# A change to a kernel

A Trainium2 kernel in Tile. Each change is traced through the code before it is run; then its result is given, and at the end why.

## The inputs

From the reference program:

~~~python
D_MODEL = 1024
BATCH = 1
SEQ = 2048
DEPTH = 1
GRID_W = 64
CTX_LEN = 256
N_MIXERS = 2
N_A_LAYERS = (DEPTH + N_MIXERS - 1) // N_MIXERS
N_B_LAYERS = DEPTH // N_MIXERS
EPS = 1e-6
HG_EXPAND = 128
HG_HEADS = D_MODEL // HG_EXPAND
HG_DK = HG_EXPAND
HG_DV = D_MODEL // HG_HEADS
HG_F = HG_HEADS * HG_DK
CHUNK = 64
D_RNN = D_MODEL
LRU_BLOCKS = 4
LRU_BW = D_RNN // LRU_BLOCKS
LRU_CONV_W = 4
LRU_C = 8.0
D_FF = 2816
FFN_CONV_W = 3
kernel_name = "hybrid_hgrn2_rglru_convffn_prefix_dit"
_drawn_inputs = setup_inputs
def setup_inputs(seed: int = 0) -> dict:
    key = jax.random.key(seed)
    ks = iter(jax.random.split(key, 32))
    nrm = lambda shape, s: jax.random.normal(next(ks), shape, jnp.float32) * s
    D = D_MODEL
    a0 = jax.random.uniform(next(ks), (N_B_LAYERS, 2, D_RNN), jnp.float32, 0.9, 0.999)
    sig = a0 ** (1.0 / LRU_C)
    lam = jnp.log(sig) - jnp.log1p(-sig)
    return {
        "x": nrm((BATCH, SEQ, D), 1.0),
        "c": nrm((BATCH, D), 1.0),
        "ctx": nrm((BATCH, CTX_LEN, D), 1.0),
        "c_ctx": nrm((D,), 1.0),
        "w_ada": nrm((DEPTH, D, 6 * D), D ** -0.5),
        "b_ada": nrm((DEPTH, 6 * D), 0.02),
        "norm_g": 1.0 + nrm((DEPTH, 2, D), 0.02),
        "hg_w_in": nrm((N_A_LAYERS, D, 5 * D), D ** -0.5),
        "hg_lb_logits": nrm((N_A_LAYERS + 1, 2, HG_F), 0.1),
        "hg_gnorm": 1.0 + nrm((N_A_LAYERS, HG_DV), 0.02),
        "hg_w_out": nrm((N_A_LAYERS, D, D), D ** -0.5),
        "lru_w_in": nrm((N_B_LAYERS, D, 2 * D_RNN), D ** -0.5),
        "lru_conv_w": nrm((N_B_LAYERS, LRU_CONV_W, D_RNN), LRU_CONV_W ** -0.5),
        "lru_conv_b": nrm((N_B_LAYERS, D_RNN), 0.02),
        "lru_wa": nrm((N_B_LAYERS, 2, LRU_BLOCKS, LRU_BW, LRU_BW), LRU_BW ** -0.5),
        "lru_ba": nrm((N_B_LAYERS, 2, D_RNN), 0.02),
        "lru_wx": nrm((N_B_LAYERS, 2, LRU_BLOCKS, LRU_BW, LRU_BW), LRU_BW ** -0.5),
        "lru_bx": nrm((N_B_LAYERS, 2, D_RNN), 0.02),
        "lru_lambda": lam,
        "lru_w_out": nrm((N_B_LAYERS, D_RNN, D), D_RNN ** -0.5),
        "ffn_w_up": nrm((DEPTH, D, 2 * D_FF), D ** -0.5),
        "ffn_conv_w": nrm((DEPTH, FFN_CONV_W, 2 * D_FF), FFN_CONV_W ** -0.5),
        "ffn_conv_b": nrm((DEPTH, 2 * D_FF), 0.02),
        "ffn_w_down": nrm((DEPTH, D_FF, D), D_FF ** -0.5),
        "final_g": 1.0 + nrm((D,), 0.02),
    }
def setup_inputs(seed=0):
    import zlib
    import numpy as np
    out = dict(_drawn_inputs(seed))
    spreads = {}
    factors = {'ctx': 8.0,
     'c_ctx': 6.804,
     'norm_g': 3.368,
     'hg_lb_logits': 8.0,
     'hg_gnorm': 4.748,
     'ffn_conv_b': 5.261,
     'final_g': 2.82}
    for name, (base, spread) in spreads.items():
        noise = np.random.default_rng([zlib.crc32(name.encode()), seed]).standard_normal(out[name].shape)
        drawn = base * np.exp(spread * noise) if base else spread * noise
        out[name] = __import__('jax').numpy.asarray(drawn.astype(out[name].dtype))
    for name, factor in factors.items():
        out[name] = (out[name] * factor).astype(out[name].dtype)
    return out
~~~

## The kernel

This version passes the check below. Parts that the changes do not touch are left out, as marked.

~~~python
import numpy as np
from contextlib import ExitStack
import concourse.bass as bass
import concourse.tile as tile
import concourse.bacc as bacc
from concourse import mybir
from concourse.bass_utils import run_bass_kernel_spmd
F32 = mybir.dt.float32
F32R = mybir.dt.float32r
BF16 = mybir.dt.bfloat16
U32 = mybir.dt.uint32
AF = mybir.ActivationFunctionType
OP = mybir.AluOpType
AX = mybir.AxisListType
PSUM = bass.MemoryType.PSUM
DRAM = bass.MemoryType.DRAM
D = 1024
T = 2048
TC = 256
NH = 8
KT = 8
NT = T // 128
FF = 2816
NFF = FF // 128
EPS = 1e-6
HALF = T // 2
HT = NT // 2
HJ = HT // 2
V_C, V_CC, V_NG, V_LB, V_GN, V_BA, V_N = 0, 8, 16, 32, 64, 65, 113
V_CW, V_CB = 0, 132
V_CN = 176
GROUPS = (
# ... lines 33 to 35 left out
UN = 384
NSC = 3
NS = 12
SEG = 33
def body(ctx, tc, a, out):
    nc = tc.nc
    pe, act, dve, pool, sp = nc.tensor, nc.scalar, nc.vector, nc.gpsimd, nc.sync
    cst = ctx.enter_context(tc.tile_pool(name="cst", bufs=1))
    dr = ctx.enter_context(tc.tile_pool(name="dr", bufs=1, space=DRAM))
    m_rows = [dr.tile([1, D], F32, name=f"m_row{i}") for i in range(4)]
    stash = [dr.tile([128, 2, NH, 2, 128], F32, name=f"stash{i}") for i in range(NT)]
    lat_d = [dr.tile([128, D], F32, name=f"lat{i}") for i in range(NT)]
    vec = cst.tile([128, V_N], F32, name="vec")
    sp.dma_start(vec, a["vecs"])
    ident = cst.tile([128, 128], F32, name="ident")
# ... lines 51 to 53 left out
    def small(name, shape=(128, 8), dt=F32):
        return cst.tile(list(shape), dt, name=name)
    mhalf = small("mhalf")
    pool.memset(mhalf, -0.5)
    def rms_scale(dst, ss, n, width):
        dve.tensor_scalar(dst, ss, 1.0 / width, EPS, OP.mult, OP.add)
        pool.tensor_tensor(dst, dst, mhalf[:, 0:n], OP.pow)
    def split(h, l, src):
        act.activation(h, src, AF.Copy)
        dve.tensor_tensor(l, src, h.bitcast(F32), OP.subtract)
# ... lines 64 to 69 left out
    def pool_(stack, name, bufs=1, **kw):
        return stack.enter_context(tc.tile_pool(name=name, bufs=bufs, reuse_waits="tile", **kw))
    def is_late(h, t):
        return h == NH - 1 and t == NT - 1
    def normalize(xt, junk, stp, on_act=False):
        ss = stp.tile([128, 1], F32, name="ss", tag="ss", bufs=2)
        rs = stp.tile([128, 1], F32, name="rs", tag="rs", bufs=2)
        act.activation(junk, xt, AF.Square, accum_out=ss)
        rms_scale(rs, ss, 1, D)
        if on_act:
            act.activation(xt, xt, AF.Copy, scale=rs)
        else:
            dve.tensor_scalar(xt, xt, rs, None, OP.mult)
    def transpose_mod(xt, hm, g, psp, A, B, tag, bufs, on_act):
        tp = psp.tile([128, 4, 128], F32, name="tp", tag=tag, bufs=bufs)
# ... lines 85 to 98 left out
    Sf = hp.tile([128, NH, 128], F32, name="Sf", tag="Sf", bufs=1)
    Sb = hp.tile([128, NH, 128], F32, name="Sb", tag="Sb", bufs=1)
# ... lines 101 to 105 left out
    PLACE = {("h", 0): 0, ("l", 0): 1, ("h", 1): 2, ("l", 1): 3, ("l", 2): 4, ("h", 2): 5}
    parts = {}
    def place(i, shape, dt, name):
        return (hq if i == 5 else hp).tile(shape, dt, name=name, tag=f"place{i}", bufs=1)
    def part(v, u):
        if (v, u) not in parts:
            parts[v, u] = place(PLACE[v, u], [128, KT, UN], F32R, f"h{v}{u}")
        return parts[v, u]
    def x_tile(p, t, bufs=1, xt=None):
        if xt is None:
            xt = p.tile([128, D], F32, name="xt", tag="xt", bufs=bufs)
        src, r = (a["x"], t) if t >= 0 else (a["ctx"], t + 2)
        sp.dma_start(xt, src[r * 128:(r + 1) * 128])
        return xt
    def put_split(hm, u, i, ks=slice(None)):
        c = slice(i * 128, (i + 1) * 128)
        split(part("h", u)[:, ks, c], part("l", u)[:, ks, c], hm[:, ks])
    def load_w(h, ty, wh, wl, p=rawp, tag="raw", bufs=2):
        raw = p.tile([128, D], F32, name="raw", tag=tag, bufs=bufs)
        sp.dma_start(raw, a["w_in"][h, ty])
        split(wh, wl, raw.rearrange("p (k n) -> p k n", k=KT))
    def load_feat(h, **kw):
        feat = []
        for ty in (2, 1):
            wh = wp.tile([128, KT, 128], F32R, name="wh", tag="wh")
            wl = wp.tile([128, KT, 128], F32R, name="wl", tag="wl")
            load_w(h, ty, wh, wl, **kw)
            feat.append((wh, wl))
        vh = wp.tile([128, KT, 384], F32R, name="vh", tag="vh", bufs=1)
        vl = wp.tile([128, KT, 384], F32R, name="vl", tag="vl", bufs=1)
        load_w(h, 0, vh[:, :, 256:], vl[:, :, 256:], **kw)
        return feat, vh, vl
    def load_vg(h, w, **kw):
        for i in range(2):
            c = slice(i * 128, (i + 1) * 128)
            load_w(h, 3 + i, w[1][:, :, c], w[2][:, :, c], **kw)
    with ExitStack() as c0:
# ... lines 143 to 147 left out
        mps = [p0s.tile([2, 512], F32, name=f"mps{n}") for n in range(4)]
        staged = [v[:, i] for p, n in ((2, 3), (5, 3), (4, 1))
                  for v in [place(p, [128, n, D], F32, "x0")] for i in range(n)]
        def early_x(j):
            xt = x_tile(None, first[j], xt=staged[j])
            junk = p0.tile([128, D], F32, name="junk", tag="hm", bufs=3)
            normalize(xt, junk, p0)
        first = [t for u in GROUPS[0] for t in u]
        for k in range(KT):
            for i in range(2):
                wt = p0.tile([128, D], F32, name="wada", tag="wada", bufs=13)
                (sp if i else act).dma_start(
                    wt, a["w_ada"][k * 128:(k + 1) * 128, i * D:(i + 1) * D])
                for n in range(2):
                    pe.matmul(mps[2 * i + n], silv[:, k, :], wt[:, n * 512:(n + 1) * 512],
                              start=k == 0, stop=k == KT - 1)
            if 3 <= k < 6:
                early_x(k - 3)
        head0 = load_feat(0, p=p0, tag="wada", bufs=13)
        m2 = [rawp.tile([2, 2, 512], F32, name="m2", tag="raw") for _ in range(2)]
        for n in range(4):
            ada_done = act.activation(m2[n // 2][:, n % 2], mps[n], AF.Copy)
        m2f = [m.rearrange("p a b -> p (a b)") for m in m2]
        mt = p0s.tile([128, 16, 2], F32, name="mt")
        for j in range(16):
            pe.transpose(mt[:, j, :], m2f[j // 8][:, j % 8 * 128:(j % 8 + 1) * 128],
                         ident[0:2, 0:2])
        for i in (1, 0):
# ... lines 176 to 178 left out
        hms = [p0.tile([128, KT, 128], F32, name="hm", tag="hm", bufs=3) for _ in range(3)]
        for g in range(2):
            ks = slice(g * 4, g * 4 + 4)
            for j, hm in enumerate(hms):
                m = 0 if first[j] >= 0 else 1
                transpose_mod(staged[j], hm, g, p0s, A1[m], B1[m], "tr", 3, (g + j) % 2)
                put_split(hm, 0, j, ks)
# ... lines 186 to 190 left out
        mx = p0.tile([128, 16], F32, name="mx")
        e2 = p0.tile([128, 2, 16], F32, name="e2")
        eb = p0.tile([128, 32], F32, name="eb")
        pool.memset(eb, float(np.e))
        dve.tensor_tensor(mx, l0, l1, OP.max)
        dve.tensor_tensor(e2[:, 0], l0, mx, OP.subtract)
        dve.tensor_tensor(e2[:, 1], l1, mx, OP.subtract)
        e2f = e2.rearrange("p a b -> p (a b)")
        pool.tensor_tensor(e2f, eb, e2f, OP.pow)
        dve.tensor_tensor(mx, e2[:, 0], e2[:, 1], OP.add)
        dve.reciprocal(mx, mx)
        dve.tensor_tensor(lb, e2[:, 0], mx, OP.mult)
        dve.tensor_tensor(oml, e2[:, 1], mx, OP.mult)
    def gate_row(g, i, bias_col, p=rawp):
        sp.dma_start(g, m_rows[i].to_broadcast([128, D]))
        b = p.tile([128, D], F32, name="raw", tag="raw")
        sp.dma_start(b, a["b_ada"][:, bias_col:bias_col + D].to_broadcast([128, D]))
        dve.tensor_tensor(g, g, b, OP.add)
    wos = {}
    def w_out_part(v, k):
        if (v, k) not in wos:
            if k < 6:
                keys = [(v, k // 3 * 3 + i) for i in range(3)]
                p = PLACE[v, k // 3]
            else:
                keys = [("h", 6), ("h", 7), ("l", 6)]
                p = 4
            w = place(p, [128, 3, D], F32R, "wo")
            wos.update({key: w[:, i] for i, key in enumerate(keys)})
        return wos[v, k]
    rest_of_wo = []
    def mixer_scan():
        gp = pool_(c1, "gp", side="right")
        xp = pool_(c1, "xp", side="right")
        ps = pool_(c1, "ps", space=PSUM)
        def in_block(m, blk):
            n = 128 // blk
            pool.affine_select(out=m, in_=m, pattern=[[-blk, n], [0, blk]],
                               compare_op=OP.is_ge, fill=0.0, base=0, channel_multiplier=1)
            pool.affine_select(out=m, in_=m, pattern=[[blk, n], [0, blk]],
                               compare_op=OP.is_ge, fill=0.0, base=blk - 1, channel_multiplier=-1)
        def mask(name):
            m = fix.tile([128, 4, 32], F32, name=name)
            pool.memset(m, 1.0)
            return m
        mf, mb, mx = mask("mf"), mask("mb"), mask("mx")
        in_block(mb, 32)
        in_block(mx.rearrange("p (a c) b -> p a (c b)", c=2), 64)
        dve.tensor_tensor(mx, mx, mb, OP.subtract)
        in_block(mf, 32)
        for m, s in ((mf, 1), (mb, -1)):
            pool.affine_select(out=m, in_=m, pattern=[[32 * s, 4], [s, 32]],
                               compare_op=OP.is_ge, fill=0.0, base=0, channel_multiplier=-s)
        mfu, mbu, mxu = [m.rearrange("p a b -> p (a b)").bitcast(U32) for m in (mf, mb, mx)]
        d1 = fix.tile([128, NS, SEG], BF16, name="d1")
        pool.memset(d1, 0.0)
        pool.memset(d1[:, :, 0:1], 1.0)
        Fs = [fix.tile([128, 2, NS, SEG], F32, name=f"F{i}") for i in range(2)]
        ABs = [[fix.tile([128, 128], F32, name=f"AB{i}{d}") for d in range(2)] for i in range(2)]
        TBs = [fix.tile([128, 4, NSC, 4], F32, name=f"TB{i}") for i in range(2)]
        TXs = [fix.tile([128, 2, NSC, 4], F32, name=f"TX{i}") for i in range(2)]
# ... lines 252 to 258 left out
        def make_h(u, i, t, xt=None):
            got = [xt]
            def load():
                got[0] = x_tile(xp, t, 2)
                junk = xp.tile([128, D], F32, name="junk", tag="junk")
                normalize(got[0], junk, xp, on_act=True)
            hms = []
            def put(g):
                if g == 0:
                    hms.append(xp.tile([128, KT, 128], F32, name="hm", tag="hm", bufs=2))
                m = 0 if t >= 0 else 1
                transpose_mod(got[0], hms[0], g, ps, A1[m], B1[m], "tr", 1, g)
                put_split(hms[0], u, i, slice(g * 4, g * 4 + 4))
            puts = [lambda: put(0), lambda: put(1)]
            return puts if xt is not None else [load] + puts
        def with_h(todo, puts, loads):
            a0, a1, b0, a2, b1, b2 = todo
            (p0, q0), (p1, q1), (p2, q2) = puts
            l0, l1, l2 = [[f] if f else [] for f in loads]
            return ([a0, p0, a1, q0] + l0 + [b0, p1, a2, q1] + l1 + [b1, p2, b2, q2] + l2)
        def mm3(o, sh, sl, mh, ml, tick=None):
            for k in range(KT):
                pe.matmul(o, sh[:, k], mh[:, k], start=k == 0, stop=False)
                pe.matmul(o, sh[:, k], ml[:, k], start=False, stop=False)
                pe.matmul(o, sl[:, k], mh[:, k], start=False, stop=k == KT - 1)
                if tick:
                    tick()
        def unit(h, w, u, tiles, todo, fine=False):
            feat, wvh, wvl = w
            s0 = sum(t < 0 for t in tiles)
            g0 = 4 * s0
            lat = slice(g0, NS)
            nq = UN - 32 * g0
            vh, vl = part("h", u), part("l", u)
            slot = count["F"] % 2
            count["F"] += 1
            F = Fs[slot]
            n_todo = len(todo)
            def fill(m=1):
                if fine and m < n_todo:
                    return
                done[0] += m
                while todo and (n_todo - len(todo)) * 6 < done[0] * n_todo:
                    todo.pop(0)()
            def tick():
                ticks[0] += 1
                while todo and (n_todo - len(todo)) * ticks[1] < ticks[0] * n_todo:
                    todo.pop(0)()
            done = [0]
# ... lines 308 to 310 left out
            for d in range(2):
                z = ps.tile([128, UN], F32, name="z", tag="pj", bufs=3)
# ... lines 313 to 319 left out
            v = gp.tile([128, NSC, 128], F32, name="v", tag="v", bufs=2)
            sts, qts = {}, {}
            def values(s, n):
                z = ps.tile([128, n], F32, name="z", tag="pj", bufs=3)
                c = slice(s * 128, (s + 1) * 128)
                mm3(z, vh[:, :, c], vl[:, :, c], wvh[:, :, 0:n], wvl[:, :, 0:n], tick)
                if n > 256:
                    qt = gp.tile([128, 128], F32, name="qt", tag="at", bufs=2)
                    act.activation(qt, z[:, 256:], AF.Copy)
                    qts[s] = qt
                act.activation(v[:, s], z[:, 0:128], AF.Copy)
                st = late
                if not is_late(h, tiles[s]):
                    st = gp.tile([128, 3, 128], F32, name="st", tag="st", bufs=4)
# ... lines 334 to 336 left out
            q = gp.tile([128, nq], F32, name="q", tag="q", bufs=2)
            if s0:
                qz = ps.tile([128, nq], F32, name="qz", tag="tr")
                for s in range(s0, NSC):
                    values(s, 384)
                    fill(1)
                    pe.transpose(qz[:, (s - s0) * 128:(s - s0 + 1) * 128], qts[s], ident)
                fill(1)
            else:
                qz = ps.tile([128, nq], F32, name="z", tag="pj", bufs=3)
# ... lines 347 to 351 left out
            S = gp.tile([128, 2, NS, SEG], F32, name="S", tag="S")
# ... lines 353 to 356 left out
            ke = gp.tile([128, 2, NS, 32], F32, name="ke", tag="ke", bufs=2)
            dve.tensor_tensor(ke[:, 0], S[:, 0, :, 0:32], S[:, 0, :, 1:SEG], OP.subtract)
            dve.tensor_tensor(ke[:, 1, :, 31::-1], S[:, 1, :, 0:32], S[:, 1, :, 1:SEG],
                              OP.subtract)
            for d in range(2):
                Fr = F[:, d, lat].rearrange("p c t -> p (c t)")[:, ::-1]
                dr_ = d1[:, lat].rearrange("p c t -> p (c t)")[:, ::-1]
                dve.tensor_tensor_scan(Fr, Fr, dr_, 1.0, OP.mult, OP.max)
            rt = gp.tile([128, 2, NS], F32, name="rt", tag="rt", bufs=2)
            dve.reciprocal(rt[:, :, lat], S[:, :, lat, 32])
            qp = gp.tile([128, 2, NS, 32], F32, name="qp", tag="qp", bufs=2)
            qv = q.rearrange("p (c t) -> p c t", t=32)
            dve.tensor_tensor(qp[:, 0, lat], qv, F[:, 0, lat, 1:SEG], OP.mult)
            dve.tensor_tensor(qp[:, 1, lat], qv, F[:, 1, lat, 32:0:-1], OP.mult)
            tot = S[:, :, :, 32].rearrange("p d (s g) -> p d s g", g=4)
            TB, TX = TBs[slot], TXs[slot]
            sd = gp.tile([128, 2, NSC], F32, name="sd", tag="sd", bufs=2)
# ... lines 374 to 385 left out
            pool.tensor_copy(TX[:, 1, :, 3], tot[:, 0, :, 2])
            def scaled(dst, src, w):
                w = w[..., None].to_broadcast(list(w.shape) + [32])
                dve.tensor_tensor(dst, src, w, OP.mult)
            def seg(x):
                return x.rearrange("p (s g) t -> p s g t", g=4)[:, s0:]
            TBf = TB.rearrange("p r s g -> p r (s g)")
            kd = gp.tile([128, 2, NS, 32], F32, name="kd", tag="kd")
            scaled(kd, ke, TBf[:, 0:4:3])
            qe = gp.tile([128, 2, NS, 32], F32, name="qe", tag="qe", bufs=2)
            scaled(qe[:, :, lat], qp[:, :, lat], rt[:, :, lat])
            qi = gp.tile([128, 2, NS, 32], F32, name="qi", tag="qi", bufs=2)
            scaled(qi[:, :, lat], qp[:, :, lat], TBf[:, 1:3, lat])
            qm = gp.tile([128, NSC, 4, 32], F32, name="qm", tag="qm", bufs=2)
            km = gp.tile([128, NSC, 4, 32], F32, name="km", tag="km", bufs=2)
            scaled(qm[:, s0:, 0:2], seg(qp[:, 0])[:, :, 0:2], TX[:, 0, s0:, 0:2])
            scaled(qm[:, s0:, 2:4], seg(qp[:, 1])[:, :, 2:4], TX[:, 0, s0:, 2:4])
            scaled(km[:, s0:, 0:2], seg(ke[:, 1])[:, :, 0:2], TX[:, 1, s0:, 0:2])
            scaled(km[:, s0:, 2:4], seg(ke[:, 0])[:, :, 2:4], TX[:, 1, s0:, 2:4])
            kx = gp.tile([128, NS, 32], F32, name="kx", tag="kx", bufs=2)
            act.activation(kx[:, g0::2], ke[:, 1, g0::2], AF.Copy)
            act.activation(kx[:, g0 + 1::2], ke[:, 0, g0 + 1::2], AF.Copy)
            if s0:
                z = ps.tile([128, s0, 128], F32, name="z", tag="pj", bufs=3)
                mm3(z, wvh[:, :, 0:128], wvl[:, :, 0:128], vh[:, :, 0:s0 * 128],
                    vl[:, :, 0:s0 * 128])
                vt = gp.tile([128, s0, 128], F32, name="vt", tag="kt", bufs=3)
                act.activation(vt, z, AF.Copy)
                z = ps.tile([128, s0, 128], F32, name="z", tag="pj", bufs=3)
                for s in range(s0):
                    pe.transpose(z[:, s], vt[:, s], ident)
                act.activation(v[:, 0:s0], z, AF.Copy)
            else:
                for s in range(NSC):
# ... lines 420 to 423 left out
            def part_a(s):
                g4 = slice(4 * s, 4 * s + 4)
                tr = ps.tile([128, 2, 128], F32, name="tr", tag="tr")
                for d in range(2):
                    pe.transpose(tr[:, d], kd[:, d, g4], ident)
                kt = gp.tile([128, 2, 128], F32, name="kt", tag="kt", bufs=3)
                act.activation(kt, tr, AF.Copy)
                kts[s] = kt
                if s < s0:
                    return
                sc = ps.tile([128, 4, 128], F32, name="sc", tag="sc", bufs=2)
                pe.matmul(sc[:, 0], ke[:, 0, g4], qe[:, 0, g4], start=True, stop=True)
                pe.matmul(sc[:, 1], ke[:, 1, g4], qe[:, 1, g4], start=True, stop=True)
                c0 = qp[:, 0, 4 * s]
                qx = bass.AP(tensor=c0.tensor, offset=c0.offset,
                             ap=[list(c0.ap[0]), [64, 2], [(NS + 1) * 32, 2], [1, 32]])
                pe.matmul(sc[:, 2], kx[:, g4], qx, start=True, stop=True)
                pe.matmul(sc[:, 3], km[:, s], qm[:, s], start=True, stop=True)
                at = gp.tile([128, 128], F32, name="at", tag="at", bufs=2)
                af, ab = ABs[count["A"] % 2]
                count["A"] += 1
                act.activation(af[0:64, 64:128], sc[0:64, 3, 64:128], AF.Copy)
                act.activation(af[64:128, 0:64], sc[64:128, 3, 0:64], AF.Copy)
                dve.copy_predicated(af, mxu, sc[:, 2])
                dve.copy_predicated(af, mbu, sc[:, 0])
                dve.copy_predicated(ab, mfu, sc[:, 1])
                dve.tensor_tensor(at, af, ab, OP.add)
                ats[s] = at
            def part_b(s):
                g4 = slice(4 * s, 4 * s + 4)
                kt = kts[s]
                kv = ps.tile([128, 2, 128], F32, name="kv", tag="kv")
                for d in range(2):
                    pe.matmul(kv[:, d], kt[:, d], v[:, s], start=True, stop=True)
                if s < s0:
                    kb = gp.tile([128, 3, 128], F32, name="kb", tag="st", bufs=4)
                    act.activation(kb[:, 0], kv[:, 0], AF.Copy)
                    kvb.append(kb[:, 0])
                    if s == 0:
# ... lines 463 to 470 left out
                o = ps.tile([128, 128], F32, name="o", tag="o")
                pe.matmul(o, qi[:, 1, g4], Sf[:, h], start=True, stop=False)
                pe.matmul(o, ats[s], v[:, s], start=False, stop=True)
                act.activation(st[:, 0], o, AF.Copy)
                act.activation(st[:, 2], kv[:, 0], AF.Copy)
                dve.scalar_tensor_tensor(Sf[:, h], Sf[:, h], sd[:, 1, s:s + 1], kv[:, 1],
                                         OP.mult, OP.add)
                t = tiles[s]
                if is_late(h, t):
                    pool.tensor_copy(st[:, 3], qi[:, 0, g4].rearrange("p g t -> p (g t)"))
                    return
                last = h == NH - 1 and t > NT - 4
                q_ = act if last else sp
                q_.dma_start(stash[t][:, 1, h], st[:, 0:2])
                q_.dma_start(stash[t][:, 0, h, 0], st[:, 2])
                sp.dma_start(stash[t][:, 0, h, 1], qi[:, 0, g4].rearrange("p g t -> p (g t)"))
            order = ((part_a, 0), (part_a, 1), (part_b, 0), (part_a, 2), (part_b, 1), (part_b, 2))
            return [lambda f=f, s=s: f(s) for f, s in order]
        ones = small("ones", (128, 1))
        pool.memset(ones, 1.0)
        def ada_rest():
            for i in range(4):
                acc = xp.tile([128, D], F32, name="acc", tag="xt", bufs=2)
                c = (2 + i) * D
                for k in range(KT):
                    raw = rawp.tile([128, D], F32, name="raw", tag="raw")
# ... lines 497 to 503 left out
                row = rawp.tile([1, D], F32, name="row", tag="raw")
                for n in range(2):
                    z = ps.tile([1, 512], F32, name="z", tag="pj", bufs=3)
                    pe.matmul(z, ones, acc[:, n * 512:(n + 1) * 512], start=True, stop=True)
                    act.activation(row[:, n * 512:(n + 1) * 512], z, AF.Copy)
                sp.dma_start(m_rows[i], row)
                yield
        def gate1():
            g1 = xp.tile([128, D], F32, name="g1", tag="junk")
            gate_row(g1, 0, 2 * D)
            g1s.append(g1)
        def out_weight(k):
            raw = rawp.tile([128, D], F32, name="raw", tag="raw")
            sp.dma_start(raw, a["w_out"][k * 128:(k + 1) * 128, :])
            dve.scalar_tensor_tensor(raw, raw, vec[:, V_GN:V_GN + 1], g1s[0], OP.mult, OP.mult)
            if k < KT - 1:
                split(w_out_part("h", k), w_out_part("l", k), raw)
            else:
                act.activation(w_out_part("h", k), raw, AF.Copy)
                rest_of_wo.append(raw)
        g1s = []
        rest = ada_rest()
        todo = [f for j in range(3, 6) for f in make_h(1, j - 3, first[j], staged[j])]
        steps, fine = 0, True
        third = [make_h(2, i, t, None if i else staged[6]) for i, t in enumerate(GROUPS[0][2])]
        new = [make_h(u, i, t) for u, tiles in enumerate(GROUPS[1]) for i, t in enumerate(tiles)]
        for g, units in enumerate(GROUPS):
            for h in range(NH):
                if g == h == 0:
                    w = head0
                else:
                    w = load_feat(h)
                    load_vg(h, w)
                for u, tiles in enumerate(units):
                    todo, fine = list(unit(h, w, u, tiles, todo, fine)), False
                    if h > 0 and steps < 16 * (g + 1):
# ... lines 540 to 563 left out
    def mrow_T(i):
        return m_rows[i].rearrange("o (k p) -> p (o k)", p=128)
# ... lines 566 to 570 left out
    RIGHT = ("B11", "T2", "T1", "T3", "B21", "B22", "T4")
    EARLY = ("B11", "B21", "B22")
    LEFT = {"B11": "A11", "T2": "S2", "T1": "S1", "T3": "S3", "B21": "A12", "B22": "S4", "T4": "A22"}
    RH = [128, HJ, 2, 4, 128]
    rhs_d = [{n: dr.tile(RH, F32, name=f"rhs{h}{n}") for n in RIGHT} for h in range(2)]
    NC = NFF // 2
    m_d = [[dr.tile([128, NC, HT, 128], F32, name=f"m{i}{k}") for k in range(2)] for i in range(2)]
    t_d = [[dr.tile([128, 512], F32, name=f"t{i}{c}") for c in range(NC)] for i in range(2)]
    h2s = ctx.enter_context(ExitStack())
    h2p = pool_(h2s, "h2p", side="right")
    rhs = {n: h2p.tile(RH, F32R, name=f"r{n}", tag=f"r{n}", bufs=1) for n in EARLY}
    conv = h2p.tile([128, V_CN + 96], F32, name="conv")
    UW = HALF + 4
    def u_tile(p, which):
        return p.tile([128, UW], F32, name=f"u{which}", tag=f"u{which}", bufs=2)
    def cols(u, odd):
        return u[:, 1:1 + HALF].rearrange("p (j o n) -> p j o n", o=2, n=128)[:, :, odd]
    def acc_mm(o, w, r, start):
        for k in range(4):
            pe.matmul(o, w[:, 0, k], r[:, :, 0, k], start=start and k == 0, stop=False,
                      skip_group_check=True)
            pe.matmul(o, w[:, 0, k], r[:, :, 1, k], start=False, stop=False, skip_group_check=True)
            pe.matmul(o, w[:, 1, k], r[:, :, 0, k], start=False, stop=k == 3, skip_group_check=True)
    def split_w(p, src, tag, bufs):
        w = p.tile([128, 2, 4, 128], F32R, name="w", tag=tag, bufs=bufs)
        split(w[:, 0], w[:, 1], src)
        return w
    fq = ctx.enter_context(ExitStack())
    qp = pool_(fq, "qp", side="right")
    PLACE_Q = {"T1": "ghl", "T2": "kq"}
    ogs2 = qp.tile([128, 2, NH, 2, 128], F32, name="og", tag="og", bufs=1)
    ghl2 = qp.tile([128, 2, 2, KT, 128], F32R, name="ghl", tag="ghl", bufs=1)
    kqs2 = qp.tile([128, 2, NH, 2, 128], F32, name="kq", tag="kq", bufs=1)
    raws = {}
    def raw_up(b):
        if not raws:
            raws["tile"] = qp.tile([128, 4, 2, 4, 128], F32, name="raw", tag="og", bufs=1)
            raws["n"] = 0
        r = raws["tile"][:, raws["n"] % 4]
        raws["n"] += 1
        sp.dma_start(r.rearrange("p i k n -> p (i k n)"), a["w_up"][b])
        return r
    def rhs_tile(n):
        if n in EARLY:
            return h2p.tile(RH, F32R, name=f"r{n}", tag=f"r{n}", bufs=1)
        if n in PLACE_Q:
            return qp.tile(RH, F32R, name=f"r{n}", tag=PLACE_Q[n], bufs=1)
        return rp.tile(RH, F32R, name=f"r{n}", tag=f"r{n}", bufs=1)
    def load_rhs(half, n):
        if half == 0 or n not in EARLY:
            rhs[n] = rhs_tile(n)
            sp.dma_start(rhs[n].bitcast(F32), rhs_d[half][n])
    class Pair:
        def __init__(self, half, c):
            self.half, self.c, self.w = half, c, {}
        def load(self):
            self.raw = [raw_up(b) for b in (self.c, NFF + self.c)]
            self.src = {"A11": self.raw[0][:, 0], "A12": self.raw[0][:, 1]}
        def sums(self, eng, s1, s2):
            (a11, a12), (a21, a22) = [[r[:, i] for i in range(2)] for r in self.raw]
            eng.tensor_tensor(s1, a21, a22, OP.add)
            eng.tensor_tensor(s2, s1, a11, OP.subtract)
            self.src = {"A11": a11, "A12": a12, "A21": a21, "A22": a22, "S1": s1, "S2": s2}
        def sums_in_place(self):
            v = self.src
            dve.tensor_tensor(v["A21"], v["A11"], v["A21"], OP.subtract)
            dve.tensor_tensor(v["A12"], v["A12"], v["S2"], OP.subtract)
            act.activation(v["A11"], v["S1"], AF.Copy)
            self.src = {"S3": v["A21"], "S4": v["A12"], "S1": v["A11"], "A22": v["A22"]}
        def split(self, n, w=None):
# ... lines 641 to 650 left out
            if w is None:
                w = wp.tile([128, 2, 4, 128], F32R, name="w", tag="w", bufs=RING)
# ... lines 653 to 655 left out
    first = [Pair(1, q) for q in range(2)]
    def mixer_out(c3):
        wn = pool_(c3, "wn", 2)
        wk = pool_(c3, "wk", 2)
        ps = pool_(c3, "ps2", 2, space=PSUM)
        wo7 = wk.tile([128, D], F32R, name="wo7", tag="wo7", bufs=1)
        wos["l", KT - 1] = wo7
        def load_stash(i, t):
            ko = (kqs2, ogs2)[i][:, t % 2]
            n = NH
            if is_late(NH - 1, t):
                n = NH - 1
                act.activation(ko[:, n], late[:, 2 - 2 * i:4 - 2 * i], AF.Copy)
            sp.dma_start(ko[:, 0:n], stash[t][:, i, 0:n])
            return ko
        kqs, gts = {}, {}
        def heads(t, between=()):
# ... lines 673 to 676 left out
            ss = wk.tile([128, NH], F32, name="ss8", tag="ss8")
            rs = wk.tile([128, NH], F32, name="rs8", tag="rs8")
            q4s = [slice(q4 * 4, (q4 + 1) * 4) for q4 in range(2)]
            ois = []
            for hs in q4s:
                oi = ps.tile([128, 4, 128], F32, name="oi", tag="oi")
# ... lines 683 to 704 left out
        def heads_T(t, og):
            gh, gl = [ghl2[:, t % 2, i] for i in range(2)]
            for q4 in range(2):
                hs = slice(q4 * 4, (q4 + 1) * 4)
                tp = ps.tile([128, 4, 128], F32, name="tp", tag="tr", bufs=4)
                for j in range(4):
                    pe.transpose(tp[:, j], og[:, q4 * 4 + j, 0], ident)
                split(gh[:, hs], gl[:, hs], tp)
            return gh, gl
        def residual(n, lat, gh, gl):
            cs = slice(n * 512, (n + 1) * 512)
            y = ps.tile([128, 512], F32, name="y", tag="y")
            for k in range(KT):
                pe.matmul(y, gh[:, k], wos["h", k][:, cs], start=k == 0, stop=False)
                pe.matmul(y, gh[:, k], wos["l", k][:, cs], start=False, stop=False)
                pe.matmul(y, gl[:, k], wos["h", k][:, cs], start=False, stop=k == KT - 1)
            dve.tensor_tensor(lat[:, cs], lat[:, cs], y, OP.add)
        def norm_steps(lat, xn):
            ss = wn.tile([128, 1], F32, name="ss", tag="ss")
            rs = wn.tile([128, 1], F32, name="rs", tag="rs")
            act.activation(xn, lat, AF.Square, accum_out=ss)
            return (lambda: rms_scale(rs, ss, 1, D),
                    lambda: None,
                    lambda: dve.tensor_scalar(xn, lat, rs, None, OP.mult))
        odd, last_put = [], []
        def put(n, t, src):
            half, j = t // HT, t % HT // 2
            if half == 1 and n in EARLY:
                split(rhs[n][:, j, 0], rhs[n][:, j, 1], src)
                return
            if t:
                w = split_w(rawp, src, "raw", 2)
                (sp if t > 1 else act).dma_start(rhs_d[half][n][:, j], w.bitcast(F32))
                return
            w = last_put.pop(0)
            split(w[:, 0], w[:, 1], src)
            act.dma_start(rhs_d[half][n][:, j], w.bitcast(F32))
        def norm2(t, xn, on_act=True):
            hm = wn.tile([128, KT, 128], F32, name="hm", tag="hm", bufs=3)
# ... lines 744 to 746 left out
            if t % 2:
                t3 = wn.tile([128, 4, 128], F32, name="t3", tag="t3")
# ... lines 749 to 773 left out
        def load_lat(t):
            lat = wn.tile([128, D], F32, name="lat", tag="lat")
            sp.dma_start(lat, a["x"][t * 128:(t + 1) * 128])
            return lat
        next_lat = load_lat(NT - 1)
        for t in range(NT - 1, -1, -1):
            lat = next_lat
            steps = ()
            if prev is not None:
                xn = wn.tile([128, D], F32, name="xn", tag="xn", bufs=1)
# ... lines 784 to 801 left out
            if t == 0:
                for q, p in enumerate(first):
                    p.split("A11", hp.tile([128, 2, 4, 128], F32R, name="w", tag=("Sf", "Sb")[q],
# ... lines 805 to 813 left out
        xn = wn.tile([128, D], F32, name="xn", tag="xn", bufs=1)
# ... lines 815 to 826 left out
        for q, p in enumerate(first):
            z = ps.tile([128, HJ, 128], F32, name="z", tag="y")
            acc_mm(z, p.w.pop("A11"), rhs["B11"], True)
            u2 = h2p.tile([128, HJ, 128], F32, name="u2", tag="u2", bufs=2)
# ... lines 831 to 841 left out
        for q, p in enumerate(first):
            u2, _ = begun[q]
            z = ps.tile([128, HJ, 128], F32, name="z", tag="oi")
# ... lines 845 to 854 left out
    ps = pool_(fp, "psa", 2, space=PSUM)
    RING = NFF // 2
    LOOK = RING - 2
    bnd = wk.tile([128, 2 * NFF, 2], F32, name="bnd", bufs=1)
    class Middle:
        def __init__(self, pair, ug, uv):
            self.p, self.r = pair, {}
            half = pair.half
            self.n = slice(1, HALF) if half else slice(0, HALF + 1)
            self.us = (ug, uv)
        def edges(self, i):
            u, b = self.us[i], i * NFF + self.p.c
            if self.p.half:
                pool.memset(u[:, HALF + 1:HALF + 2], 0.0)
                pool.tensor_copy(bnd[:, b], u[:, 1:3])
            else:
                pool.memset(u[:, 0:1], 0.0)
                pool.tensor_copy(u[:, HALF + 1:HALF + 3], bnd[:, b])
        def tap(self, i, k):
# ... lines 874 to 876 left out
            if k == 1:
                self.edges(i)
                self.r[i] = wk.tile([128, UW], F32, name="r", tag=f"r{i}")
# ... lines 880 to 901 left out
    def mid_steps(ms):
        m0, m1 = ms
        both = lambda m, i: [lambda: (m.tap(i, 1), m.tap(i, 0)), lambda: m.tap(i, 2)]
        return (both(m0, 1) + both(m1, 1) + both(m0, 0) + both(m1, 0)
                + [m0.out, m1.out])
# ... lines 907 to 916 left out
    def b_block(i, j, c, raw):
        r = (i * NC + c) * 128
        sp.dma_start(raw, a["w_down"][r:r + 128, j * 512:(j + 1) * 512])
        return raw
    def a_block(i, k, c, raw):
        sp.dma_start(raw, m_d[i][k][:, c].rearrange("p j n -> p (j n)"))
        return raw
    def right_split(s, src):
        w = wp.tile([128, 2, 512], F32R, name="wd", tag="w", bufs=RING)
        split(w[:, 0], w[:, 1], src)
        rights[s] = w[:, 0], w[:, 1]
    first_raw = []
    ring = {}
    def raw_down():
        if not ring:
            ring["tile"] = h2p.tile([128, 4, HALF], F32, name="rawd", tag="rB11", bufs=1)
            ring["n"] = 0
        ring["n"] += 1
        return ring["tile"][:, (ring["n"] - 1) % 4]
    def down_begin(i):
# ... lines 937 to 945 left out
        if i == 12:
            ms = h2p.tile([128, 2, 2, HALF], F32R, name="ms", tag="rB21", bufs=1)
# ... lines 948 to 957 left out
    def prepare(g):
        if g >= len(todo):
            return
        half, s, n, q, pairs = todo[g]
        for p in pairs[:q + 1]:
            if id(p) not in loaded:
                loaded.add(id(p))
                p.load()
                p.sums(pool, *[wk.tile([128, 4, 128], F32, name=n, tag=n) for n in ("s1", "s2")])
        pairs[q].split(LEFT[n])
# ... lines 968 to 971 left out
    with tc.high_priority(offset=tc.cur_priority - behind[0]):
# ... lines 973 to 976 left out
    for g, (half, s, n, q, pairs) in enumerate(todo):
# ... lines 978 to 981 left out
        if n == "B11":
            z = bank["a", q] = ps.tile([128, HJ, 128], F32, name="za", tag="za")
            acc_mm(z, w, r, True)
            u2s[q] = h2p.tile([128, HJ, 128], F32, name="u2", tag="u2", bufs=2)
            act.activation(u2s[q], z, AF.Copy)
        elif n == "T2":
            z = ps.tile([128, HJ, 128], F32, name="zb", tag="zb")
            acc_mm(z, w, r, True)
            dve.tensor_tensor(u2s[q], u2s[q], z, OP.add)
        elif n == "T1":
            z = bank["d", q] = ps.tile([128, HJ, 128], F32, name="zd", tag="zd")
# ... lines 993 to 995 left out
        elif n == "T3":
            z = bank["c", q] = ps.tile([128, HJ, 128], F32, name="zc", tag="zc")
# ... lines 998 to 1023 left out
    ps = pool_(fb, "psb", 8, space=PSUM)
    def gate_rows():
        gt = h2p.tile([128, 3, D], F32, name="gt", tag="rB11", bufs=1)
        g2, fg, b = [gt[:, k] for k in range(3)]
        sp.dma_start(g2, m_rows[3].to_broadcast([128, D]))
        sp.dma_start(b, a["b_ada"][:, 5 * D:].to_broadcast([128, D]))
        sp.dma_start(fg, a["final_g"].to_broadcast([128, D]))
        return g2, fg, b
    sums = mk.tile([128, 2, NT], F32, name="sums")
    ST = [128, HT, 512]
    P = h2p.tile(ST, F32, name="P", tag="rB22", bufs=1)
    X = mk.tile(ST, F32, name="X")
    st = {}
    def left_raw():
        return wk.tile([128, HALF], F32, name="lr", tag="lr", bufs=4)
# ... lines 1039 to 1052 left out
    def left_split(s, width, src, **kw):
        h = mk.tile([128, HALF], F32R, name="mh", tag="mh", bufs=3)
        l = mk.tile([128, HALF], F32R, name="ml", tag="ml", bufs=3)
        lefts[s] = h, l
        h, l = h[:, 0:width], l[:, 0:width]
        if kw:
            h, l = [v.rearrange("p (c n) -> p c n", **kw) for v in (h, l)]
        split(h, l, src)
    def make_left(s, raw):
        ph = s // NC
        if 1 <= ph <= 3:
            dve.tensor_tensor(raw[0], raw[0], raw[1], OP.add if ph == 1 else OP.subtract)
        left_split(s, HALF, raw[0])
        if ph == 4:
            s4 = S[:, s % NC].rearrange("p j n -> p (j n)")
            dve.tensor_tensor(s4, raw[0], s4, OP.subtract)
    def load_right(s):
# ... lines 1070 to 1076 left out
        for i, blk in enumerate(blocks):
            if i == len(blocks) - 1:
                r = h2p.tile([128, 512], F32, name="u2", tag="u2", bufs=2)
            else:
                r = wk.tile([128, 512], F32, name="rr", tag="rr", bufs=2)
# ... lines 1082 to 1087 left out
    def make_right(s, raw):
        ph, c = divmod(s, NC)
        if len(raw) > 1:
            dve.tensor_tensor(raw[0], raw[0], raw[1], OP.subtract)
            if ph < 3:
                sp.dma_start(t_d[ph - 1][c], raw[0])
        if ph > 4:
            gate2(ph - 5, raw[0])
        right_split(s, raw[0])
    def product(z, l, r, start, stop):
        (lh, ll), (rh, rl) = l, r
        pe.matmul(z, lh, rh, start=start, stop=False, skip_group_check=True)
        pe.matmul(z, lh, rl, start=False, stop=False, skip_group_check=True)
        pe.matmul(z, ll, rh, start=False, stop=stop, skip_group_check=True)
    def gate2(dh, v):
        dve.tensor_tensor(v, v, st["g2"][:, dh * 512:(dh + 1) * 512], OP.mult)
    def residual2(t, dh, v):
        cs = slice(dh * 512, (dh + 1) * 512)
        lat = wk.tile([128, 512], F32, name="latd", tag="latd", bufs=3)
        sp.dma_start(lat, lat_d[t][:, cs])
        gate2(dh, v)
        dve.tensor_tensor(v, v, lat, OP.add)
    def square(t, dh, v):
        sq = wk.tile([128, 512], F32, name="sq", tag="sq", bufs=1)
        act.activation(sq, v, AF.Square, accum_out=sums[:, dh, t:t + 1])
    def finish(t, vs):
        ss = wk.tile([128, 1], F32, name="ssf", tag="ssf", bufs=2)
        rs = wk.tile([128, 1], F32, name="rsf", tag="rsf", bufs=2)
        dve.tensor_tensor(ss, sums[:, 0, t:t + 1], sums[:, 1, t:t + 1], OP.add)
        rms_scale(rs, ss, 1, D)
        for i, v in enumerate(vs):
            cs = slice(i * 512, (i + 1) * 512)
            dve.scalar_tensor_tensor(v, v, rs, st["fg"][:, cs], OP.mult, OP.mult)
            sp.dma_start(out[t * 128:(t + 1) * 128, cs], v)
# ... lines 1122 to 1137 left out
                def c22(j=j, w=w):
                    dve.tensor_tensor(X[:, j], X[:, j], w, OP.add)
                    residual2(2 * j + 1, 0, X[:, j])
                    residual2(2 * j + 1, 1, w)
                    square(2 * j + 1, 1, w)
# ... lines 1143 to 1145 left out
                def c11(j=j):
                    residual2(2 * j, 0, P[:, j])
                    square(2 * j, 0, P[:, j])
# ... lines 1149 to 1151 left out
                def c21(j=j):
                    square(2 * j + 1, 0, X[:, j])
                    finish(2 * j + 1, (X[:, j], st["c22", j]))
# ... lines 1155 to 1158 left out
    N = 6 * NC
    def ahead(s):
        for t in range(len(raws_l), min(s + 4, N if s >= 4 else 6)):
            raws_l[t] = load_left(t)
        for t in range(len(raws_r), min(s + 6, N + NC)):
            raws_r[t] = load_right(t)
        for t in range(len(lefts), min(s + 3, N)):
            make_left(t, raws_l[t])
        for t in range(len(rights), min(s + 5, N + NC)):
            make_right(t, raws_r[t])
    S = V = None
    for s in range(N):
        ph, c = divmod(s, NC)
        if s == 4:
# ... lines 1173 to 1176 left out
            S = wk.tile([128, NC, HT, 128], F32, name="S")
        if s == 4 * NC // 2:
            V = h2p.tile(ST, F32, name="V", tag="rB21", bufs=1)
# ... lines 1180 to 1185 left out
        if c == 0 and ph in (0, 4, 5):
            ys = [ps.tile([128, 512], F32, name="y", tag="y") for _ in range(HT)]
# ... lines 1188 to 1201 left out
    def prepare_last(i):
        if i < len(pieces):
            j, cs = pieces[i]
            left_split(N + i, len(cs) * 128, S[:, cs.start:cs.stop, j], n=128)
    for i in range(2):
        prepare_last(i)
    for i, (j, cs) in enumerate(pieces):
        prepare_last(i + 2)
        if cs.start == 0:
            z = ps.tile([128, 512], F32, name="y", tag="y")
# ... lines 1212 to 1235 left out
def kernel(**inputs):
    arrs = layout(**inputs)
    nc = bacc.Bacc("TRN2", target_bir_lowering=False, num_devices=1, dynamic_dma_scratch_size=2048)
    aps = {n: nc.dram_tensor(f"in_{n}_dram", v.shape, F32, kind="ExternalInput").ap()
           for n, v in arrs.items()}
    out = nc.dram_tensor("out_0_dram", (T, D), F32, kind="ExternalOutput").ap()
    with tile.TileContext(nc) as tc:
        with ExitStack() as ctx:
            body(ctx, tc, aps, out)
    r = run_bass_kernel_spmd(nc, [{f"in_{n}_dram": v for n, v in arrs.items()}], core_ids=[0])
    return r.results[0]["out_0_dram"].reshape(1, T, D)
~~~

## The check

Each version is built for the chip and then run in the instruction-level simulator with its race detector on. The run must end, and the outputs must be finite and agree with the reference within bounds. A version can fail by a data race, a semaphore race, a deadlock, NaN or inf, wrong values, a read of memory that it has not written, or a refusal by the build. The simulator fills memory that was never written with NaN and refuses most reads of bytes that still belong to an earlier tile. Tile gives a tile its slot at its first write; tiles of one tag take their slots in the order in which the code first writes them, while other ready work may be reordered; a deadlock over slots is found when the kernel is built. The race detector takes semaphore waits and drains, with what follows from them, as order. Queue order serves between TensorE's matmuls and transposes, except in the row-tile case below; on another engine it does not order a compute instruction's write after an earlier compute instruction's read, whatever the distance. It also counts as data races, when nothing orders them, two engines on one PSUM bank and 32-partition quadrant, reads included; two matmuls from different row tiles of one tiling mode into one bank and quadrant; and two Pool instructions in which different Q7 cores both read or both write the same 16 partitions, the cores being counted from each operand's start partition. A wait on an engine's compute instruction covers its earlier compute instructions. Most reads of SBUF or PSUM bytes last written under another tensor's name are refused, padding included.

## Change 1, to the kernel above

~~~diff
--- before.py
+++ after.py
@@ -233,15 +233,13 @@
             m = fix.tile([128, 4, 32], F32, name=name)
             pool.memset(m, 1.0)
             return m
-        mf, mb, mx = mask("mf"), mask("mb"), mask("mx")
-        in_block(mb, 32)
-        in_block(mx.rearrange("p (a c) b -> p a (c b)", c=2), 64)
-        dve.tensor_tensor(mx, mx, mb, OP.subtract)
-        in_block(mf, 32)
+        mf, mb = mask("mf"), mask("mb")
+        for m in (mf, mb):
+            in_block(m.rearrange("p (a c) b -> p a (c b)", c=2), 64)
         for m, s in ((mf, 1), (mb, -1)):
             pool.affine_select(out=m, in_=m, pattern=[[32 * s, 4], [s, 32]],
                                compare_op=OP.is_ge, fill=0.0, base=0, channel_multiplier=-s)
-        mfu, mbu, mxu = [m.rearrange("p a b -> p (a b)").bitcast(U32) for m in (mf, mb, mx)]
+        mfu, mbu = [m.rearrange("p a b -> p (a b)").bitcast(U32) for m in (mf, mb)]
         d1 = fix.tile([128, NS, SEG], BF16, name="d1")
         pool.memset(d1, 0.0)
         pool.memset(d1[:, :, 0:1], 1.0)
@@ -392,8 +390,6 @@
             TBf = TB.rearrange("p r s g -> p r (s g)")
             kd = gp.tile([128, 2, NS, 32], F32, name="kd", tag="kd")
             scaled(kd, ke, TBf[:, 0:4:3])
-            qe = gp.tile([128, 2, NS, 32], F32, name="qe", tag="qe", bufs=2)
-            scaled(qe[:, :, lat], qp[:, :, lat], rt[:, :, lat])
             qi = gp.tile([128, 2, NS, 32], F32, name="qi", tag="qi", bufs=2)
             scaled(qi[:, :, lat], qp[:, :, lat], TBf[:, 1:3, lat])
             qm = gp.tile([128, NSC, 4, 32], F32, name="qm", tag="qm", bufs=2)
@@ -402,9 +398,15 @@
             scaled(qm[:, s0:, 2:4], seg(qp[:, 1])[:, :, 2:4], TX[:, 0, s0:, 2:4])
             scaled(km[:, s0:, 0:2], seg(ke[:, 1])[:, :, 0:2], TX[:, 1, s0:, 0:2])
             scaled(km[:, s0:, 2:4], seg(ke[:, 0])[:, :, 2:4], TX[:, 1, s0:, 2:4])
-            kx = gp.tile([128, NS, 32], F32, name="kx", tag="kx", bufs=2)
-            act.activation(kx[:, g0::2], ke[:, 1, g0::2], AF.Copy)
-            act.activation(kx[:, g0 + 1::2], ke[:, 0, g0 + 1::2], AF.Copy)
+            def halves(x, first):
+                c = x[:, 0, g0 + first]
+                w = x.ap[-1][1] if len(x.ap) > 3 else 0
+                step = c.ap[-1][1] if w else 1
+                return bass.AP(tensor=c.tensor, offset=c.offset,
+                               ap=[list(c.ap[0]), [(NS + 1 - 2 * first) * step, 2],
+                                   [2 * step, (NS - g0) // 2], [int(bool(w)), 32]])
+            for x, first in ((qp, 1), (ke, 0)):
+                dve.tensor_tensor(halves(x, first), halves(x, first), halves(rt, first), OP.mult)
             if s0:
                 z = ps.tile([128, s0, 128], F32, name="z", tag="pj", bufs=3)
                 mm3(z, wvh[:, :, 0:128], wvl[:, :, 0:128], vh[:, :, 0:s0 * 128],
@@ -431,20 +433,15 @@
                 kts[s] = kt
                 if s < s0:
                     return
-                sc = ps.tile([128, 4, 128], F32, name="sc", tag="sc", bufs=2)
-                pe.matmul(sc[:, 0], ke[:, 0, g4], qe[:, 0, g4], start=True, stop=True)
-                pe.matmul(sc[:, 1], ke[:, 1, g4], qe[:, 1, g4], start=True, stop=True)
-                c0 = qp[:, 0, 4 * s]
-                qx = bass.AP(tensor=c0.tensor, offset=c0.offset,
-                             ap=[list(c0.ap[0]), [64, 2], [(NS + 1) * 32, 2], [1, 32]])
-                pe.matmul(sc[:, 2], kx[:, g4], qx, start=True, stop=True)
-                pe.matmul(sc[:, 3], km[:, s], qm[:, s], start=True, stop=True)
+                sc = ps.tile([128, 3, 128], F32, name="sc", tag="sc", bufs=2)
+                pe.matmul(sc[:, 2], km[:, s], qm[:, s], start=True, stop=True)
+                pe.matmul(sc[:, 0], ke[:, 0, g4], qp[:, 0, g4], start=True, stop=True)
+                pe.matmul(sc[:, 1], ke[:, 1, g4], qp[:, 1, g4], start=True, stop=True)
                 at = gp.tile([128, 128], F32, name="at", tag="at", bufs=2)
                 af, ab = ABs[count["A"] % 2]
                 count["A"] += 1
-                act.activation(af[0:64, 64:128], sc[0:64, 3, 64:128], AF.Copy)
-                act.activation(af[64:128, 0:64], sc[64:128, 3, 0:64], AF.Copy)
-                dve.copy_predicated(af, mxu, sc[:, 2])
+                act.activation(af[0:64, 64:128], sc[0:64, 2, 64:128], AF.Copy)
+                act.activation(af[64:128, 0:64], sc[64:128, 2, 0:64], AF.Copy)
                 dve.copy_predicated(af, mbu, sc[:, 0])
                 dve.copy_predicated(ab, mfu, sc[:, 1])
                 dve.tensor_tensor(at, af, ab, OP.add)
~~~

### Trace

1. The diff, hunk by hunk.
 - Masks: `mx` and `mxu` go. `mf` and `mb` are built with 64-wide blocks in place of 32-wide ones.
 - `qe` (tag "qe", bufs 2) and its `scaled` call go.
 - `kx` (tag "kx") and its two ACT copies go. `halves` is added, with two in-place DVE multiplies on `qp` and `ke` by `rt`.
 - `part_a`: `sc` shrinks from 4 to 3 slices (2048 to 1536 bytes, one bank). Four matmuls become three, the far one moves to `sc[:, 2]` and is issued first, and the `mxu` copy goes.

2. Masks. `m.rearrange("p (a c) b -> p a (c b)", c=2)` gives [128, 2, 64]. `in_block(.., 64)` has n = 2: it keeps p − 64a >= 0, then 64a + 63 − p >= 0. This is the 64-diagonal. The triangle for `mf` (s=1) keeps column >= p; `mb` keeps p >= column. Rows are keys and columns queries, since `ats[s]` is the stationary operand against `v`. All of it is Pool work on SBUF, with Tile ordering the steps. The masks are right.

3. Coverage of `af` and `ab`. The ACT copies write the 64-off-diagonal quadrants of `af`; `mbu` writes key >= query inside 64; `mfu` writes `ab` for query >= key inside 64. The rest of `af`, now query > key anywhere inside 64, must hold zero. Before the change the strict triangle inside 32 already needed that. The initialisation of `ABs` is not printed (lines 252 to 258), so whether it spans the newly unwritten cells is not shown. The old `add` read the whole of both tiles, and `ab` needed zeros almost everywhere, so nothing printed points to a gap.

4. `halves` addresses with g0 = 0. For `qp`, first=1: `c = x[:, 0, 1]`, width 32, step 32. The pattern is [(12+1−2)·32 = 352, 2], [64, 6], [1, 32]. The start is element 32, so direction 0 gets blocks 1, 3, .., 11. Adding 352 gives 384, which is direction 1 block 0, then 2, .., 10. For `ke`, first=0: the start is 0, then 13·32 = 416, which is direction 1 block 1, on to block 11. For `rt` there are three dims, so `w` = 0 and step 1: [11 or 13, 2], [2, 6], [0, 32], the same blocks broadcast. The last element stays inside 768. With s0 = 2, g0 = 8 and the count is 2: blocks 8 to 11, exactly where `rt[:, :, lat]` is written. Three free dims and SBUF operands suit DVE. Bounds and initialisation close here.

5. Does scaling in place spoil another reader? `kd`, `qi`, `qm` and `km` read `ke` and `qp` earlier in the code, and Tile tracks those reads against the later write. `part_a` reads `ke` and `qp` after it. The printed tail uses `kd`, `qi`, `km` and `qm` only. The hand-built access patterns name the same tensor, as the removed `qx` did. `for x, first in` makes `first` local to `unit`; no printed line of `unit` reads the outer one. No fault is found here.

6. Algebra. Write tot for the 32-block product. Direction 0 has keys carrying the prefix and queries the suffix: same-block pairs need 1/tot once, while an even query with an odd key needs none.
 - Even keys and odd queries are divided. Even/even and odd/odd each get one 1/tot. Even query with odd key gets none.
 - Direction 1 mirrors this: even queries and odd keys are divided, and odd query with even key gets none.
 So all selected entries are correct.

7. PSUM. `sc` occupies one bank per buffer. Each matmul has `start=True, stop=True` and its own columns. The Trainium skill's PSUM page says that a first matmul clears bits and not data, so `sc[:, 2]` survives the next two. ACT and DVE reads of the bank are ordered against PE by Tile. The removed slots only free SBUF, and `ke` and `qp` stay at two buffers, so no new slot wait appears.

8. What of the entries not selected? In direction 0, an odd query with an even key holds qp/tot_odd times ke/tot_even. Before the change every `sc[:, 0]` and `sc[:, 1]` entry carried at most one 1/tot, and `sc[:, 2]` none. Now the wrong-side entries carry two.

9. Size. `factors` makes `hg_lb_logits` spread 0.8, so l0 − l1 has spread about 1.13. Over 2048 direction-feature pairs the lowest `lb` is near 0.02, and some twenty or more are below 0.05. `norm_g` is about 3.37 and the silu-driven scale spread about 0.6, so the gate pre-activation has spread near 3.9. The lines computing the gate are left out; `lb` and `oml` suggest f = lb + oml·sigmoid(z).
 - For lb = 0.02 the mean of −ln f is about 1.27, with spread 1.35. Over 64 steps this is about 81 ± 11.
 - For lb = 0.05 it is about 70 ± 10.
 - fp32 overflows at about 88.7.
 - Each head has 16 tiles, with four odd/even block pairs each, in two directions. Across them, some sums exceed 88 almost certainly.
 One block alone gives about 41, at worst about 60, so `rt` and the scaled operands stay finite; the matmul result does not.

10. Is the overflow harmless? `dve.copy_predicated(af, mbu, sc[:, 0])` selects only the finite side, so `at` and the output would remain finite and right. However, queries have both signs, so a sum over 128 features can meet inf, or inf minus inf. The DVE instruction takes the whole slice as its input. The check counts NaN or inf on the way. Whether that covers unselected operands of a predicated copy is not shown.

11. Weighing. Addressing, algebra, masks, banks and slots hold up. The one serious finding is overflow in the masked part of `sc[:, 0]` and `sc[:, 1]`, very probable on any schedule and first met when `part_a` runs on a feature with low `lb`. The forecast is a non-finite value on the way. A pass remains open if unselected values are ignored, in which case the riskiest new access is the in-place `halves` write, closed by its lying after `km` in the code.

Verdict before the run: it produces NaN or inf (chance of passing: 42 in 100).

### Result

The version produced NaN or inf.

~~~text
NonfiniteError: sc_879 has 1 nonfinite elements, 0.006103515625%
~~~

## Trying a fix

Steps 8 and 9 of the trace found this. The percentage in the message is one of 16384 elements, one [128, 128] slice of `sc_879`, as a doubly divided wrong-side sum would leave. A repair can keep divided queries away from divided keys in `sc[:, 0]` and `sc[:, 1]`.

~~~diff
--- before.py
+++ after.py
@@ -436,6 +436,14 @@
                 sc = ps.tile([128, 3, 128], F32, name="sc", tag="sc", bufs=2)
                 pe.matmul(sc[:, 2], km[:, s], qm[:, s], start=True, stop=True)
-                pe.matmul(sc[:, 0], ke[:, 0, g4], qp[:, 0, g4], start=True, stop=True)
-                pe.matmul(sc[:, 1], ke[:, 1, g4], qp[:, 1, g4], start=True, stop=True)
+                for d in range(2):
+                    e = 1 - d
+                    co = sc[:, d].rearrange("p (j o t) -> p j o t", o=2, t=32)
+                    pe.matmul(co[:, :, d], ke[:, d, g4], qp[:, d, 4 * s + d:4 * s + 4:2],
+                              start=True, stop=True)
+                    c = ke[:, d, 4 * s + e]
+                    kr = bass.AP(tensor=c.tensor, offset=c.offset,
+                                 ap=[list(c.ap[0]), [64, 2], [0, 2], [1, 32]])
+                    pe.matmul(co[:, :, e], kr, qp[:, d, 4 * s + e:4 * s + 4:2],
+                              start=True, stop=True)
                 at = gp.tile([128, 128], F32, name="at", tag="at", bufs=2)
                 af, ab = ABs[count["A"] % 2]
~~~

Undivided queries meet all keys; divided queries meet only undivided key blocks, each repeated into its neighbour's rows. Every entry then carries at most one reciprocal, selected entries are unchanged, and all 128 columns of both slices are written. The three-slice bank, masks and in-place scaling stay. The risks are the zero step in a stationary operand, the strided PSUM columns, and the `ABs` initialisation, which is not printed. A pass is likely. Chance of passing: 80 in 100.

The patched version was refused by the build.

~~~text
AssertionError: matmul: the stationary operand (lhsT) lowers to [[768, 128], [64, 2], [0, 2], [1, 32]], which must be a [K, M] pattern with exactly one free dimension (got 4 dims including the partition dim); slice or rearrange lhsT so its free dims merge (the compiler back end: "RHS AP can only have one free dimension")
  line 283, in mm3: tick()
  line 304, in tick: todo.pop(0)()
  line 493, in <lambda>: return [lambda f=f, s=s: f(s) for f, s in order]
  line 446, in part_a: pe.matmul(co[:, :, e], kr, qp[:, d, 4 * s + e:4 * s + 4:2],
~~~

### A second try, on top of the first

The run shows that the first patch fell short: the build refused it, so its cause was not tested. The refused stationary operand is `kr`, printed as [[768, 128], [64, 2], [0, 2], [1, 32]]. The [0, 2] repeats each 32-wide block, so the three free dims cannot merge into the single one that the build demands. The matmul before it, with stepped queries and stepped output columns, was accepted. A repair needs contiguous undivided keys for the divided queries: odd blocks of direction 0 and even blocks of direction 1. These share one [128, NS, 32] tile exactly, the removed `kx`. The change's removal of `kx` and its two ACT copies is therefore the part to restore; dividing whole direction slices would bring back the double division.

~~~diff
--- before.py
+++ after.py
@@ -399,4 +399,7 @@
             scaled(km[:, s0:, 0:2], seg(ke[:, 1])[:, :, 0:2], TX[:, 1, s0:, 0:2])
             scaled(km[:, s0:, 2:4], seg(ke[:, 0])[:, :, 2:4], TX[:, 1, s0:, 2:4])
+            kx = gp.tile([128, NS, 32], F32, name="kx", tag="kx", bufs=2)
+            act.activation(kx[:, g0::2], ke[:, 1, g0::2], AF.Copy)
+            act.activation(kx[:, g0 + 1::2], ke[:, 0, g0 + 1::2], AF.Copy)
             def halves(x, first):
                 c = x[:, 0, g0 + first]
@@ -441,8 +444,5 @@
                     pe.matmul(co[:, :, d], ke[:, d, g4], qp[:, d, 4 * s + d:4 * s + 4:2],
                               start=True, stop=True)
-                    c = ke[:, d, 4 * s + e]
-                    kr = bass.AP(tensor=c.tensor, offset=c.offset,
-                                 ap=[list(c.ap[0]), [64, 2], [0, 2], [1, 32]])
-                    pe.matmul(co[:, :, e], kr, qp[:, d, 4 * s + e:4 * s + 4:2],
+                    pe.matmul(co[:, :, e], kx[:, g4], qp[:, d, 4 * s + e:4 * s + 4:2],
                               start=True, stop=True)
                 at = gp.tile([128, 128], F32, name="at", tag="at", bufs=2)
~~~

`kx[:, g4]` is contiguous and merges to one free dim, as in the passing kernel. It copies only blocks that `halves` leaves undivided. Rows of the other direction's keys stay finite and are masked off, so no entry carries two reciprocals. The restored tag fits beside the removed `qe`. What remains is the interleaved output columns in the simulator and an unprinted `ABs` initialisation; both look likely to hold. Chance of passing: 85 in 100.

The patched version passed the check.

The run confirms that the overflow is gone with both hunks together; neither was run alone, nor on a chip. This is a cure: no product in `sc[:, 0]` or `sc[:, 1]` carries two reciprocals, and no check is loosened. It gives up `kx`'s removal and makes five matmuls into `sc` per tile, against the change's three. "dividing whole direction slices would bring back the double division" is false of queries divided against undivided keys: `qe` divided whole slices with one reciprocal per product.

## Why change 1 failed

The rule of the check is that every element of the float data a predicated copy reads has to stay finite, including those that its mask discards: here `dve.copy_predicated` takes the whole slice `sc[:, 0]` or `sc[:, 1]` as its input. In the passing kernel, `qe` divided queries only and met undivided `ke`, while `kx` and `qx` were both undivided, so each product in the first three slices of `sc` carried at most one reciprocal.

On a chip, not run, the code leaves unselected elements uncopied, so likely only the checker objects.

The trace in hindsight. Step 8 decided it. One number in step 9 is false: "some twenty or more are below 0.05". With its own spread of 1.13, 0.05 lies 2.6 deviations out, a tail of about 0.0046, or nine or ten of 2048. The conclusion stands. Step 9 also guessed the gate formula from left-out lines, and step 3 left the `ABs` initialisation open. The result settles step 10's doubt: an unselected element is enough for a refusal. Step 4's reading of `halves` is borne out: the patched version keeps that function unchanged and passes.

To carry over. When a scale is folded into both matmul operands, work out the range of every element of the result that a later instruction reads, including the entries its mask discards, because the checker examines the whole input of a predicated copy.
